# A change to a kernel

A Trainium2 kernel in Tile for eight cores. Each change is traced through the code before it is run; then its result is given, and at the end why.

## The inputs

From the reference program:

~~~python
D_MODEL = 1024
BATCH = 1
SEQ = 1024
DEPTH = 1
HEAD_DIM = 64
MIX_WIDTH = D_MODEL
ATTN_WIDTH = MIX_WIDTH // 2
FOURIER_WIDTH = MIX_WIDTH - ATTN_WIDTH
N_FOURIER_GROUPS = FOURIER_WIDTH // HEAD_DIM
N_Q_HEADS = ATTN_WIDTH // HEAD_DIM
Q_PER_KV = 4
N_KV_HEADS = N_Q_HEADS // Q_PER_KV
KV_WIDTH = N_KV_HEADS * HEAD_DIM
IN_PROJ_WIDTH = FOURIER_WIDTH + ATTN_WIDTH + 2 * KV_WIDTH
WINDOW = 128
BLOCK = 128
N_BUCKETS = 32
MAX_DISTANCE = 128
N_EXPERTS = 16
CAPACITY_FACTOR = 2
D_EXPERT = 1024
N_ADA = 6
EPS = 1e-6
kernel_name = "hybrid_fourier_window_gqa_ec_moe_block"
_drawn_inputs = setup_float32
def setup_float32(seed: int = 0) -> dict:
    key = jax.random.key(0)
    ks = jax.random.split(key, 18)
    f32 = jnp.float32
    nrm = lambda k, shape, s: jax.random.normal(k, shape, f32) * s
    L, D = DEPTH, D_MODEL
    return {
        "x": nrm(ks[0], (BATCH, SEQ, D), 1.0),
        "c": nrm(ks[1], (BATCH, D), 1.0),
        "rel_bias": nrm(ks[2], (N_BUCKETS, N_Q_HEADS), 0.5),
        "w_ada": nrm(ks[3], (L, D, N_ADA * D), 0.5 * D ** -0.5),
        "b_ada": nrm(ks[4], (L, N_ADA * D), 0.02),
        "norm_mix_g": 1.0 + nrm(ks[5], (L, D), 0.02),
        "norm_ffn_g": 1.0 + nrm(ks[6], (L, D), 0.02),
        "w_in": nrm(ks[7], (L, D, IN_PROJ_WIDTH), D ** -0.5),
        "w_fourier": nrm(ks[8], (L, N_FOURIER_GROUPS, HEAD_DIM, HEAD_DIM), HEAD_DIM ** -0.5),
        "b_fourier": nrm(ks[9], (L, N_FOURIER_GROUPS, HEAD_DIM), 0.02),
        "q_norm_g": 1.0 + nrm(ks[10], (L, HEAD_DIM), 0.02),
        "k_norm_g": 1.0 + nrm(ks[11], (L, HEAD_DIM), 0.02),
        "sink": nrm(ks[12], (L, N_Q_HEADS), 1.0),
        "w_out": nrm(ks[13], (L, MIX_WIDTH, D), MIX_WIDTH ** -0.5),
        "w_router": nrm(ks[14], (L, D, N_EXPERTS), D ** -0.5),
        "w_gate": nrm(ks[15], (L, N_EXPERTS, D, D_EXPERT), D ** -0.5),
        "w_up": nrm(ks[16], (L, N_EXPERTS, D, D_EXPERT), D ** -0.5),
        "w_down": nrm(ks[17], (L, N_EXPERTS, D_EXPERT, D), D_EXPERT ** -0.5),
    }
def setup_float32(seed=0):
    import zlib
    import numpy as np
    out = dict(_drawn_inputs(seed))
    spreads = {}
    factors = {'rel_bias': 4.848,
     'b_ada': 3.583,
     'norm_mix_g': 8.0,
     'norm_ffn_g': 8.0,
     'b_fourier': 8.0,
     'q_norm_g': 8.0,
     'k_norm_g': 8.0,
     'sink': 8.0}
    for name, (base, spread) in spreads.items():
        noise = np.random.default_rng([zlib.crc32(name.encode()), seed]).standard_normal(out[name].shape)
        drawn = base * np.exp(spread * noise) if base else spread * noise
        out[name] = __import__('jax').numpy.asarray(drawn.astype(out[name].dtype))
    for name, factor in factors.items():
        out[name] = (out[name] * factor).astype(out[name].dtype)
    return out
def setup_inputs():
    return {k: jnp.asarray(v).astype(jnp.bfloat16) for k, v in setup_float32(0).items()}
~~~

## The kernel

This version passes the check below. Parts that the changes do not touch are left out, as marked.

~~~python
import numpy as np
from concourse import bass, mybir
A = mybir.AluOpType
AF = mybir.ActivationFunctionType
AX = mybir.AxisListType
BF = mybir.dt.bfloat16
F16 = mybir.dt.float16
F32 = mybir.dt.float32
ALL8 = ("core_a", "core_b", "hbm")
NEG = -1e30
EPS = 1e-6
SYNC = mybir.DependencyInfo(mybir.DependencyClass.Sync, mybir.DependencyReason.DATA)
I32 = mybir.dt.int32
GROUP = [list(range(8))]
def input_shard_spec():
    return {
        "w_ada": (None, None, ALL8),
        "b_ada": (None, ALL8),
# ... lines 19 to 22 left out
def _constants():
# ... lines 24 to 26 left out
    cs = np.zeros((8, 128, 8, 256), np.float16)
    for r in range(8):
        for k in range(8):
            cs[r, :, k, :128] = cos[k * 128:(k + 1) * 128, r * 128:(r + 1) * 128]
            cs[r, :, k, 128:] = sin[k * 128:(k + 1) * 128, r * 128:(r + 1) * 128]
# ... lines 32 to 34 left out
    for h in range(2):
        s = slice(64 * h, 64 * h + 64)
# ... lines 37 to 44 left out
        else:
            bucket = int((first <= abs(rel)).sum()) - 1 + (16 if rel > 0 else 0)
            onehot[bucket, m] = 1
    edge = np.zeros((8, 2), np.float32)
    edge[0, 0] = NEG
    edge[7, 1] = NEG
    return cs.reshape(8, 128, 2048), dc, onehot, edge
def kernel(tc, ins, outs):
    nc = tc.nc
    out = outs[0]
    cs_np, dc_np, oh_np, edge_np = _constants()
    cs_d = nc.inline_tensor(cs_np, name="dft_cs")
    dc_d = nc.inline_tensor(dc_np, name="dft_ch")
    oh_d = nc.inline_tensor(oh_np, name="bucket_onehot")
    edge_d = nc.inline_tensor(edge_np, name="edge_mask")
    scr = nc.dram_tensor("bias_rows", [8, 512], BF)
    V, S, G, T, Y = nc.vector, nc.scalar, nc.gpsimd, nc.tensor, nc.sync
    def after(later, earlier):
        tc.add_manual_dep(later.ins, earlier.ins.name, SYNC, reason="keep the DMA engines free for an exchange")
        return later
    order = tc.manual_schedule(engines={mybir.EngineType.PE, mybir.EngineType.SP})
    with tc.sbuf_pool(name="keep", bufs=1) as keep, tc.psum_pool(name="ps", bufs=4) as pp, \
            tc.psum_pool(name="pt", bufs=2) as ptt, tc.psum_pool(name="ph", bufs=2) as phh, order:
        def bank(dt=F32):
            return pp.tile([128, 512 if dt == F32 else 1024], dt, name="ps")
        def tbank(dt=F32):
# ... lines 71 to 84 stand in the diff
        id16 = keep.tile([128, 128], F16, name="id16")
        idbf = keep.tile([128, 128], BF, name="idbf")
        id32 = keep.tile([128, 128], F32, name="id32")
        flip = keep.tile([128, 128], BF, name="flip")
        ltm = keep.tile([128, 128], F16, name="ltm")
        iota = keep.tile([128, 128], F16, name="iota")
        pidx = keep.tile([128, 1], F32, name="pidx")
# ... lines 92 to 97 stand in the diff
            G.affine_select(out=t[:], in_=t[:], compare_op=op, fill=0.0, base=base,
                            pattern=[[pattern_step, 128]], channel_multiplier=cm)
        one_cm = tc.sbuf_pool(name="one", bufs=1)
        rot_cm = tc.sbuf_pool(name="rot", bufs=3)
# ... lines 102 to 131 stand in the diff
            diag_like(flip, 1, -127, A.is_equal, 1)
            diag_like(id32, -1, 0, A.is_equal, 1)
            diag_like(ltm, 1, 0, A.is_gt, -1)
            G.iota(iota[:], pattern=[[1, 128]], base=0, channel_multiplier=0, allow_small_or_imprecise_dtypes=True)
# ... lines 136 to 141 stand in the diff
                S.activation(out=dst, in_=dst, func=AF.Exp, scale=-0.5)
            ce = one.tile([128, 8], F32, name="ce")
            V.tensor_scalar(out=ce[:], in0=c8[:], scalar1=-1.0, scalar2=80.0, op0=A.mult, op1=A.min)
            S.activation(out=ce[:], in_=ce[:], func=AF.Exp)
            V.tensor_scalar_add(ce[:], ce[:], 1.0)
            V.reciprocal(ce[:], ce[:])
            ca = one.tile([128, 8], F16, name="ca")
            V.tensor_tensor(out=ca[:], in0=ce[:], in1=c8[:], op=A.mult)
            mps = hbank()
            for k in range(8):
                for j in range(6):
                    T.matmul(mps[:, j:j + 1], lhsT=wada[:, k, j * 128:j * 128 + 128], rhs=ca[:, k:k + 1],
                             start=(k == 0 and j == 0), stop=False, skip_group_check=True)
            for j in range(6):
                T.matmul(mps[:, j:j + 1], lhsT=bada[:, j * 128:j * 128 + 128], rhs=ones16[0:1, 0:1], start=False, stop=(j == 5), skip_group_check=True)
            mod_me = one.tile([128, 6], F32, name="mod_me")
            gate1 = V.tensor_copy(mod_me[:], mps[:, 0:6])
            inc = cc.remote_dma_broadcast_einops(mod_all[:], mod_me[:], remote_sem=cc.sems[0], repeat="R p j -> S p R j")
            cc.wait_inc(cc.sems[0], inc, acquire=[mod_all[:]])
            bps = tbank()
            T.matmul(bps[0:8, :], lhsT=rb[:], rhs=oh[:], start=True, stop=True)
            S.copy(brow[:], bps[0:8, :])
# ... lines 164 to 172 stand in the diff
            Y.dma_start(out=sink[:], in_=ins["sink"][0].partition_broadcast(128))
            edge = one.tile([128, 2], F32, name="edge")
            Y.dma_start(out=edge[:], in_=edge_d[bass.ds(pid, 1), :].to_broadcast([128, 2]))
            dc = one.tile([128, 256], F16, name="dc")
            Y.dma_start(out=dc[:], in_=dc_d[:, :])
            wf = one.tile([128, 4, 128], BF, name="wf")
            V.memset(wf[:], 0.0)
            for h in range(2):
                Y.dma_start(out=wf[64 * h:64 * h + 64, :, 64 * h:64 * h + 64],
# ... lines 182 to 187 stand in the diff
            V.tensor_copy(vec[:], sps[:, 0:32])
            qk_g = one.tile([128, 1], F32, name="qk_g")
            V.scalar_tensor_tensor(out=qk_g[:], in0=vec[:, 20:21], scalar=0.125, in1=vec[:, 21:22], op0=A.mult, op1=A.mult)
            xss = one.tile([128, 3], F32, name="xss")
            xrs = one.tile([128, 3], F32, name="xrs")
            dg = one.tile([128, 3, 128], F16, name="dg")
            xnT = one.tile([128, 8, 384], F16, name="xnT")
            hT = one.tile([128, 8, 384], F16, name="hT")
            for t in (1, 0, 2):
                junk = rot.tile([128, 1024], BF, name="junk")
                S.activation(out=junk[:], in_=xt[:, t], func=AF.Square, accum_out=xss[:, t:t + 1])
                rsqrt(xrs[:, t:t + 1], xss[:, t:t + 1], 1.0 / 1024)
                V.tensor_scalar(out=dg[:, t], in0=id16[:], scalar1=xrs[:, t:t + 1], scalar2=None, op0=A.mult)
                for half in range(2):
                    tps = bank()
                    for i in range(4):
                        d = half * 4 + i
                        T.matmul(tps[:, i * 128:(i + 1) * 128], lhsT=xt[:, t, d * 128:(d + 1) * 128], rhs=dg[:, t], start=True, stop=True)
                    dst = xnT[:, half * 4:half * 4 + 4, t * 128:(t + 1) * 128]
                    if half == 0:
                        V.tensor_copy(dst, tps[:].rearrange("p (a b) -> p a b", a=4))
                    else:
                        S.copy(dst, tps[:].rearrange("p (a b) -> p a b", a=4))
# ... lines 211 to 268 stand in the diff
            for ct in range(4):
                fps = tbank()
                T.matmul(fps[:, 0:128], lhsT=dc[:, 0:128], rhs=wf[:, ct], start=True, stop=True)
                T.matmul(fps[:, 128:256], lhsT=dc[:, 128:256], rhs=wf[:, ct], start=True, stop=True)
                S.copy(ab[:, ct], fps[:, 0:256])
            mx = one.tile([128, 8], F32, name="mx")
            nm = one.tile([128, 8], F32, name="nm")
            den = one.tile([128, 8], F32, name="den")
            yps = hbank()
# ... lines 278 to 284 stand in the diff
                lo = slice(64 * kv, 64 * kv + 64)
                lps = bank()
                T.matmul(lps[:, 0:384], lhsT=flip[:], rhs=bias[:, h], start=True, stop=False)
# ... lines 288 to 294 stand in the diff
                lo = slice(64 * kv, 64 * kv + 64)
# ... lines 296 to 302 stand in the diff
                    V.tensor_copy(pT[:], ptp[:, 0:384])
                return pT, lo
# ... lines 305 to 334 stand in the diff
            g1b = one.tile([128, 1024], F32, name="g1b")
            for dst, base in ((g1b, 16), (g2b, 40)):
                for half in range(2):
                    gps = bank()
                    for i in range(4):
                        col = base + half * 4 + i
                        T.matmul(gps[:, i * 128:(i + 1) * 128], lhsT=mod16[:, col:col + 1].to_broadcast([128, 128]), rhs=id16[:], start=True, stop=True)
# ... lines 342 to 348 stand in the diff
            V.tensor_tensor(out=den[:], in0=den[:], in1=sk[:], op=A.add)
            V.reciprocal(den[:], den[:])
# ... lines 351 to 417 stand in the diff
                        gate3 = V.tensor_copy(arow[e][:, half * 512:(half + 1) * 512], aps[:])
            wd = [two.tile([128, 8, 1024], BF, name=f"wd{e}") for e in range(2)]
            wu[1] = two.tile([128, 8, 1024], BF, name="wu1")
            for w, name, e in ((wu, "w_up", 0), (wg, "w_gate", 1), (wu, "w_up", 1)):
                src = ins[name][0, e].rearrange("(k p) f -> p k f", p=128)
                for q in range(4):
                    after(Y.dma_start(out=w[e][:, 2 * q:2 * q + 2], in_=src[:, 2 * q:2 * q + 2]), gate3)
            for c in range(4):
                for e in range(2):
                    src = ins["w_down"][0, e].rearrange("(k p) f -> p k f", p=128)
                    Y.dma_start(out=wd[e][:, :, c * 256:(c + 1) * 256], in_=src[:, :, c * 256:(c + 1) * 256])
            rkp = hbank()
            first = True
            def count(lhs, col, weight):
# ... lines 432 to 443 stand in the diff
                for e in range(2):
# ... lines 445 to 461 stand in the diff
                for J in range(8):
                    count(eqs[e][:, J], e * 8 + J, ones16[:, 0:1])
            rank = two.tile([128, 2, 8], F32, name="rank")
            V.tensor_scalar(out=rank[:].rearrange("p e j -> p (e j)"), in0=rkp[:, 0:16], scalar1=64.0 * n_sign, scalar2=None, op0=A.add)
# ... lines 466 to 478 stand in the diff
                for i in range(4):
                    f = half * 4 + i
                    for d in range(8):
                        T.matmul(ps[:, i * 128:(i + 1) * 128], lhsT=w[e][:, d, f * 128:(f + 1) * 128], rhs=xT[:, d, e * 128:(e + 1) * 128], start=(d == 0), stop=(d == 7))
                return ps
            pT = [two.tile([128, 1024], BF, name=f"pickT{e}") for e in range(2)]
            for e in range(2):
                sgs = []
                for half in range(2):
                    gp = project(wg, e, half)
                    sg = rot2.tile([128, 512], F32, name="sg")
                    S.activation(out=sg[:], in_=gp[:], func=AF.Silu)
                    sgs.append(sg)
                for half in range(2):
                    rps2 = tbank()
                    for i in range(4):
                        J = half * 4 + i
                        T.transpose(rps2[:, i * 128:(i + 1) * 128], rank[:, e, J:J + 1].to_broadcast([128, 128]), id32[:])
                    sl = slice(half * 512, half * 512 + 512)
                    V.scalar_tensor_tensor(out=pT[e][:, sl], in0=rps2[:], scalar=pidx[:], in1=arow[e][:, sl], op0=A.is_equal, op1=A.mult)
                for half in range(2):
                    up = project(wu, e, half)
                    V.tensor_tensor(out=act[e][:, half * 4:half * 4 + 4].rearrange("p a b -> p (a b)"), in0=sgs[half][:], in1=up[:], op=A.mult)
            recv = keep.tile([128, 4, 8, 256], BF, name="wg0")
            out_all = keep.tile([128, 4, 8, 256], BF, name="wu0")
            parts = {}
            with tc.collective(replica_groups=GROUP, shared_outs=[recv[:], out_all[:]], sems=8) as cc:
                def down(c):
                    sl = slice(c * 256, c * 256 + 256)
                    yp = bank()
                    ysb = rot2.tile([128, 2, 256], BF, name="ysb")
                    for e in range(2):
                        for f in range(8):
                            T.matmul(yp[:, e * 256:(e + 1) * 256], lhsT=act[e][:, f], rhs=wd[e][:, f, sl], start=(f == 0), stop=(f == 7))
                    S.copy(ysb[:, 0], yp[:, 0:256])
                    V.tensor_copy(ysb[:, 1], yp[:, 256:512])
                    part = two.tile([128, 8, 256], BF, name=f"part{c}")
                    for jj in range(4):
                        pps = bank() if jj % 2 else tbank()
                        for k in range(2):
                            J = jj * 2 + k
                            for e in range(2):
                                T.matmul(pps[:, k * 256:(k + 1) * 256], lhsT=pT[e][:, J * 128:(J + 1) * 128], rhs=ysb[:, e], start=(e == 0), stop=(e == 1))
                        dst = part[:, 2 * jj:2 * jj + 2].rearrange("p a b -> p (a b)")
                        if jj % 2:
                            S.copy(dst, pps[:])
                        else:
                            V.tensor_copy(dst, pps[:])
                    inc = cc.remote_dma_broadcast_einops(recv[:, c], part[:], remote_sem=cc.sems[c], rearrange="R p S c -> S p R c")
                    cc.wait_inc(cc.sems[c], inc, acquire=[recv[:, c]])
                def finish(c):
                    sl = slice(c * 256, c * 256 + 256)
                    fps = hbank()
                    for R in range(8):
                        T.matmul(fps[:, 0:256], lhsT=idbf[:], rhs=recv[:, c, R], start=(R == 0), stop=(R == 7))
                    tmp = rot2.tile([128, 256], F32, name="tmp")
                    fin = rot2.tile([128, 256], BF, name="fin")
                    V.tensor_tensor(out=tmp[:], in0=fps[:, 0:256], in1=g2b[:, sl], op=A.mult)
                    V.tensor_tensor(out=fin[:], in0=tmp[:], in1=x1[:, sl], op=A.add)
                    inc = cc.remote_dma_broadcast_einops(out_all[:, c], fin[:], remote_sem=cc.sems[4 + c], repeat="R p c -> S p R c")
                    cc.wait_inc(cc.sems[4 + c], inc, acquire=[out_all[:, c]])
                    Y.dma_start(out=out[0].rearrange("(r p) c -> p r c", p=128)[:, :, sl], in_=out_all[:, c])
# ... lines 541 to 548 left out
~~~

## The check

Each version is built for the chip and then run in the instruction-level simulator with its race detector on. The run must end, and the outputs must be finite and agree with the reference within bounds. A version can fail by a data race, a semaphore race, a deadlock, NaN or inf, wrong values, a read of memory that it has not written, or a refusal by the build. The simulator fills memory that was never written with NaN and refuses most reads of bytes that still belong to an earlier tile. Tile gives a tile its slot at its first write; tiles of one tag take their slots in the order in which the code first writes them, while other ready work may be reordered; a deadlock over slots is found when the kernel is built. The race detector takes semaphore waits and drains, with what follows from them, as order. Queue order serves between TensorE's matmuls and transposes, except in the row-tile case below; on another engine it does not order a compute instruction's write after an earlier compute instruction's read, whatever the distance. It also counts as data races, when nothing orders them, two engines on one PSUM bank and 32-partition quadrant, reads included; two matmuls from different row tiles of one tiling mode into one bank and quadrant; and two Pool instructions in which different Q7 cores both read or both write the same 16 partitions, the cores being counted from each operand's start partition. A wait on an engine's compute instruction covers its earlier compute instructions. Most reads of SBUF or PSUM bytes last written under another tensor's name are refused, padding included.

## Change 1, to the kernel above

~~~diff
--- before.py
+++ after.py
@@ -71,14 +71,12 @@
             return ptt.tile([128, 512 if dt == F32 else 1024], dt, name="pt")
         def hbank(dt=F32):
             return phh.tile([128, 512 if dt == F32 else 1024], dt, name="ph")
-        S.preload_act_table_set("natural_log_exp_and_others")
-        pid = Y.partition_id()
         wg = [keep.tile([128, 8, 1024], BF, name=f"wg{e}") for e in range(2)]
         wu = [keep.tile([128, 8, 1024], BF, name="wu0"), None]
         xn_all = [keep.tile([128, 8, 256], F16, name=f"xn_all{c}") for c in range(4)]
         x1 = keep.tile([128, 1024], F32, name="x1")
         g2b = keep.tile([128, 1024], F32, name="g2b")
-        aff_r = keep.tile([128, 8, 2], F32, name="aff_r")
+        aff_r = keep.tile([128, 8, 3], F32, name="aff_r")
         mod_all = keep.tile([128, 8, 6], F32, name="mod_all")
         u_all = keep.tile([128, 8, 512], F16, name="u_all")
         G2 = keep.tile([128, 8], F32, name="G2")
@@ -92,6 +90,7 @@
         eps = keep.tile([128, 1], F32, name="eps")
         ones16 = keep.tile([128, 8], F16, name="ones16")
         half16 = keep.tile([128, 1], F16, name="half16")
+        code = keep.tile([128, 8, 2], I32, name="code")
         mod = mod_all[:].rearrange("p r j -> p (r j)")
         def diag_like(t, pattern_step, base, op, cm):
             V.memset(t[:], 1.0)
@@ -102,30 +101,30 @@
         with tc.collective(replica_groups=GROUP, shared_outs=[mod_all[:], u_all[:], aff_r[:]] + [t[:] for t in xn_all], sems=7) as cc, \
                 one_cm as one, rot_cm as rot:
             c8 = one.tile([128, 8], BF, name="c8")
-            Y.dma_start(out=c8[:], in_=ins["c"][0].rearrange("(p k) -> p k", p=128))
+            S.dma_start(out=c8[:], in_=ins["c"][0].rearrange("(p k) -> p k", p=128))
             wada = one.tile([128, 8, 768], BF, name="wada")
             w_ada = ins["w_ada"][0].rearrange("(p k) e -> p k e", p=128)
             for q in range(4):
                 Y.dma_start(out=wada[:, 2 * q:2 * q + 2], in_=w_ada[:, 2 * q:2 * q + 2])
+            pid = Y.partition_id()
+            S.preload_act_table_set("natural_log_exp_and_others")
             bada = one.tile([1, 768], BF, name="bada")
-            Y.dma_start(out=bada[:], in_=ins["b_ada"][:, :])
+            S.dma_start(out=bada[:], in_=ins["b_ada"][:, :])
             rb = one.tile([33, 8], BF, name="rb")
             V.memset(rb[32:33], NEG)
-            Y.dma_start(out=rb[0:32], in_=ins["rel_bias"][:, :])
+            S.dma_start(out=rb[0:32], in_=ins["rel_bias"][:, :])
             oh = one.tile([33, 512], F16, name="oh")
-            Y.dma_start(out=oh[:], in_=oh_d[:, :])
+            S.dma_start(out=oh[:], in_=oh_d[:, :])
             xt = one.tile([128, 3, 1024], BF, name="xt")
-            Y.dma_start(out=xt[:, 1], in_=ins["x"][0, bass.ds(pid * 128, 128), :])
+            for t, shift in ((1, 0), (0, 7), (2, 1)):
+                Y.dma_start(out=xt[:, t], in_=ins["x"][0, bass.ds(((pid + shift) % 8) * 128, 128), :])
             small = one.tile([32, 128], BF, name="small")
             V.memset(small[:], 0.0)
-            Y.dma_start(out=small[0:8], in_=ins["norm_mix_g"][0].rearrange("(k p) -> k p", p=128))
-            Y.dma_start(out=small[8:16], in_=ins["norm_ffn_g"][0].rearrange("(k p) -> k p", p=128))
-            Y.dma_start(out=small[16:20], in_=ins["b_fourier"][0].rearrange("(k g) d -> k (g d)", g=2))
-            for h in range(2):
-                Y.dma_start(out=small[20:21, 64 * h:64 * h + 64], in_=ins["q_norm_g"][:, :])
-                Y.dma_start(out=small[21:22, 64 * h:64 * h + 64], in_=ins["k_norm_g"][:, :])
-            Y.dma_start(out=xt[:, 0], in_=ins["x"][0, bass.ds(((pid + 7) % 8) * 128, 128), :])
-            Y.dma_start(out=xt[:, 2], in_=ins["x"][0, bass.ds(((pid + 1) % 8) * 128, 128), :])
+            S.dma_start(out=small[0:8], in_=ins["norm_mix_g"][0].rearrange("(k p) -> k p", p=128))
+            S.dma_start(out=small[8:16], in_=ins["norm_ffn_g"][0].rearrange("(k p) -> k p", p=128))
+            S.dma_start(out=small[16:20], in_=ins["b_fourier"][0].rearrange("(k g) d -> k (g d)", g=2))
+            for row, name in ((20, "q_norm_g"), (21, "k_norm_g")):
+                S.dma_start(out=small[row:row + 1].rearrange("o (h c) -> o h c", h=2), in_=ins[name][:, :].unsqueeze(1).to_broadcast([1, 2, 64]))
             brow = one.tile([8, 512], BF, name="brow")
             diag_like(id16, -1, 0, A.is_equal, 1)
             diag_like(idbf, -1, 0, A.is_equal, 1)
@@ -136,6 +135,8 @@
             G.iota(pidx[:], pattern=[[0, 1]], base=0, channel_multiplier=1, allow_small_or_imprecise_dtypes=True)
             V.memset(ones16[:], 1.0)
             V.memset(half16[:], 0.5)
+            for R in range(8):
+                V.memset(code[:, R], 2 * (7 - R))
             V.memset(eps[:], EPS)
             def rsqrt(dst, src, scale):
                 S.activation(out=dst, in_=src, func=AF.Ln, scale=scale, bias=eps[:])
@@ -164,9 +165,8 @@
             Y.dma_start(out=scr[:, :], in_=brow[:])
             win = one.tile([128, 8, 1280], BF, name="win")
             w_in = ins["w_in"][0].rearrange("(k p) e -> p k e", p=128)
-            after(Y.dma_start(out=win[:, :, 1024:1280], in_=w_in[:, :, 1024:1280]), gate1)
-            Y.dma_start(out=win[:, :, 512:1024], in_=w_in[:, :, 512:1024])
-            Y.dma_start(out=win[:, :, 0:512], in_=w_in[:, :, 0:512])
+            for q in range(4):
+                after(Y.dma_start(out=win[:, 2 * q:2 * q + 2], in_=w_in[:, 2 * q:2 * q + 2]), gate1)
             bias = one.tile([128, 8, 384], BF, name="bias")
             Y.dma_start(out=bias[:], in_=bass.AP(scr[:, :].tensor, 0, [[1, 128], [512, 8], [1, 384]]))
             sink = one.tile([128, 8], BF, name="sink")
@@ -182,6 +182,8 @@
                             in_=ins["w_fourier"][0].rearrange("(k g) c d -> g c k d", g=2)[h])
             wr = one.tile([128, 8, 16], BF, name="wr")
             Y.dma_start(out=wr[:], in_=ins["w_router"][0].rearrange("(k p) e -> p k e", p=128))
+            cs = one.tile([128, 8, 256], F16, name="cs")
+            Y.dma_start(out=cs[:].rearrange("p k c -> p (k c)"), in_=cs_d[bass.ds(pid, 1), :, :].rearrange("o p c -> (o p) c"))
             sps = tbank(BF)
             T.transpose(sps[:, 0:32], small[:], idbf[0:32, 0:32])
             vec = one.tile([128, 32], F32, name="vec")
@@ -211,58 +213,55 @@
             G1 = one.tile([128, 8], F32, name="G1")
             V.scalar_tensor_tensor(out=G1[:], in0=mod[:, 8:16], scalar=1.0, in1=vec[:, 0:8], op0=A.add, op1=A.mult)
             for d in range(8):
-                V.tensor_scalar(out=hT[:, d], in0=xnT[:, d], scalar1=G1[:, d:d + 1], scalar2=mod[:, d:d + 1], op0=A.mult, op1=A.add)
+                if d % 2:
+                    S.activation(out=hT[:, d], in_=xnT[:, d], func=AF.Identity, scale=G1[:, d:d + 1], bias=mod[:, d:d + 1])
+                else:
+                    V.tensor_scalar(out=hT[:, d], in0=xnT[:, d], scalar1=G1[:, d:d + 1], scalar2=mod[:, d:d + 1], op0=A.mult, op1=A.add)
             V.scalar_tensor_tensor(out=G2[:], in0=mod[:, 32:40], scalar=1.0, in1=vec[:, 8:16], op0=A.add, op1=A.mult)
             mod16 = one.tile([128, 48], F16, name="mod16")
             V.tensor_copy(mod16[:], mod)
             v_sb = one.tile([128, 3, 128], F16, name="v_sb")
             kT = one.tile([128, 384], F16, name="kT")
-            kss = one.tile([128, 6], F32, name="kss")
+            kss = one.tile([128, 14], F32, name="kss")
             kn = one.tile([128, 3, 128], F16, name="kn")
             kbank = [bank(), bank()]
-            for t in range(3):
-                kps = kbank[t // 2][:, (t % 2) * 256:(t % 2) * 256 + 256]
-                for d in range(8):
-                    T.matmul(kps, lhsT=hT[:, d, t * 128:(t + 1) * 128], rhs=win[:, d, 1024:1280], start=(d == 0), stop=(d == 7))
-            qps = bank()
+            qps, ups = bank(), bank()
             for d in range(8):
+                for t in range(3):
+                    T.matmul(kbank[t // 2][:, (t % 2) * 256:(t % 2) * 256 + 256], lhsT=hT[:, d, t * 128:(t + 1) * 128], rhs=win[:, d, 1024:1280],
+                             start=(d == 0 and t != 1), stop=(d == 7), skip_group_check=True)
                 T.matmul(qps[:], lhsT=hT[:, d, 128:256], rhs=win[:, d, 512:1024], start=(d == 0), stop=(d == 7))
+                T.matmul(ups[:], lhsT=hT[:, d, 128:256], rhs=win[:, d, 0:512], start=(d == 0), stop=(d == 7))
+            sqk = one.tile([128, 3, 128], F32, name="sqk")
+            sqq = one.tile([128, 512], F32, name="sqq")
+            u_me = one.tile([128, 512], F16, name="u_me")
+            ksrc = [kbank[b][:].rearrange("p (t c) -> p t c", t=2) for b in range(2)]
+            S.square(sqk[:, 0:2], ksrc[0][:, :, 0:128])
+            S.square(sqk[:, 2:3], ksrc[1][:, 0:1, 0:128])
+            S.square(sqq[:], qps[:])
+            V.tensor_copy(u_me[:], ups[:])
+            V.tensor_reduce(out=kss[:, 0:6], in_=sqk[:].rearrange("p t (h c) -> p (t h) c", c=64), op=A.add, axis=AX.X)
+            V.tensor_reduce(out=kss[:, 6:14], in_=sqq[:].rearrange("p (h c) -> p h c", h=8), op=A.add, axis=AX.X)
+            rsqrt(kss[:, 0:6], kss[:, 0:6], 1.0 / 64)
+            rsqrt(kss[:, 6:14], kss[:, 6:14], 1.0 / 64)
+            inc = cc.remote_dma_broadcast_einops(u_all[:], u_me[:], remote_sem=cc.sems[1], repeat="R p c -> S p R c")
+            cc.wait_inc(cc.sems[1], inc, acquire=[u_all[:]])
             for b, n in ((0, 2), (1, 1)):
-                src = kbank[b][:].rearrange("p (t c) -> p t c", t=2)[:, 0:n]
-                kk = src[:, :, 0:128]
-                sq = rot.tile([128, 512], F32, name="sq")
-                S.square(sq[:, 0:n * 128].rearrange("p (t c) -> p t c", t=n), kk)
-                ss = kss[:, 4 * b:4 * b + 2 * n]
-                V.tensor_reduce(out=ss, in_=sq[:, 0:n * 128].rearrange("p (h c) -> p h c", c=64), op=A.add, axis=AX.X)
-                rsqrt(ss, ss, 1.0 / 64)
-                for t in range(n):
-                    V.tensor_tensor(out=kn[:, 2 * b + t].rearrange("p (h c) -> p h c", h=2), in0=src[:, t, 0:128].rearrange("p (h c) -> p h c", h=2),
-                                    in1=ss[:, 2 * t:2 * t + 2].unsqueeze(2).to_broadcast([128, 2, 64]), op=A.mult)
-                S.copy(v_sb[:, 2 * b:2 * b + n], src[:, :, 128:256])
-            sq = rot.tile([128, 512], F32, name="sq")
-            S.square(sq[:], qps[:])
-            qss = one.tile([128, 8], F32, name="qss")
-            V.tensor_reduce(out=qss[:], in_=sq[:].rearrange("p (h c) -> p h c", h=8), op=A.add, axis=AX.X)
-            rsqrt(qss[:], qss[:], 1.0 / 64)
-            qpair = one.tile([128, 4, 2, 64], F16, name="qpair")
-            V.tensor_tensor(out=qpair[:].rearrange("p i k c -> p k i c"), in0=qps[:].rearrange("p (k i c) -> p k i c", k=2, i=4),
-                            in1=qss[:].rearrange("p (k i) -> p k i", k=2).unsqueeze(3).to_broadcast([128, 2, 4, 64]), op=A.mult)
+                V.tensor_tensor(out=kn[:, 2 * b:2 * b + n].rearrange("p t (h c) -> p t h c", h=2), in0=ksrc[b][:, 0:n, 0:128].rearrange("p t (h c) -> p t h c", h=2),
+                                in1=kss[:, 4 * b:4 * b + 2 * n].rearrange("p (t h) -> p t h", t=n).unsqueeze(3).to_broadcast([128, n, 2, 64]), op=A.mult)
+                S.copy(v_sb[:, 2 * b:2 * b + n], ksrc[b][:, 0:n, 128:256])
             ktp = tbank(F16)
             for t in range(3):
                 T.transpose(ktp[:, t * 128:(t + 1) * 128], kn[:, t], id16[:])
-            V.tensor_copy(kT[:], ktp[:, 0:384])
+            S.copy(kT[:], ktp[:, 0:384])
+            qpair = one.tile([128, 4, 2, 64], F16, name="qpair")
+            V.tensor_tensor(out=qpair[:].rearrange("p i k c -> p k i c"), in0=qps[:].rearrange("p (k i c) -> p k i c", k=2, i=4),
+                            in1=kss[:, 6:14].rearrange("p (k i) -> p k i", k=2).unsqueeze(3).to_broadcast([128, 2, 4, 64]), op=A.mult)
             qT = one.tile([128, 4, 128], F16, name="qT")
             qtp = tbank(F16)
             for i in range(4):
                 T.transpose(qtp[:, i * 128:(i + 1) * 128], qpair[:, i].rearrange("p k c -> p (k c)"), id16[:])
             V.tensor_scalar(out=qT[:], in0=qtp[:, 0:512].rearrange("p (i q) -> p i q", i=4), scalar1=qk_g[:], scalar2=None, op0=A.mult)
-            u_me = one.tile([128, 512], F16, name="u_me")
-            ups = bank()
-            for d in range(8):
-                T.matmul(ups[:], lhsT=hT[:, d, 128:256], rhs=win[:, d, 0:512], start=(d == 0), stop=(d == 7))
-            S.copy(u_me[:], ups[:])
-            inc = cc.remote_dma_broadcast_einops(u_all[:], u_me[:], remote_sem=cc.sems[1], repeat="R p c -> S p R c")
-            cc.wait_inc(cc.sems[1], inc, acquire=[u_all[:]])
             V.tensor_scalar(out=bias[:, :, 0:128], in0=bias[:, :, 0:128], scalar1=edge[:, 0:1], scalar2=None, op0=A.add)
             V.tensor_scalar(out=bias[:, :, 256:384], in0=bias[:, :, 256:384], scalar1=edge[:, 1:2], scalar2=None, op0=A.add)
             ab = one.tile([128, 4, 256], F16, name="ab")
@@ -278,7 +277,6 @@
             prs, lpss = {}, {}
             yT = one.tile([128, 8, 128], F16, name="yT")
             cu = one.tile([128, 4, 256], F16, name="cu")
-            cs = one.tile([128, 8, 256], F16, name="cs")
             gates = {}
             def logits(h):
                 kv, i = h // 4, h % 4
@@ -288,7 +286,7 @@
                 T.matmul(lps[:, 0:384], lhsT=qT[lo, i], rhs=kT[lo, :], start=False, stop=True)
                 gates[h] = V.tensor_reduce(out=mx[:, h:h + 1], in_=lps[:, 0:384], op=A.max, axis=AX.X)
                 V.tensor_scalar(out=nm[:, h:h + 1], in0=mx[:, h:h + 1], scalar1=sink[:, h:h + 1], scalar2=-1.0, op0=A.max, op1=A.mult)
-                prs[h] = rot.tile([128, 384], F16, name="pr")
+                prs[h] = rot.tile([128, 384], F16, name="pr", bufs=5)
                 S.activation(out=prs[h][:], in_=lps[:, 0:384], func=AF.Exp, bias=nm[:, h:h + 1], accum_out=den[:, h:h + 1])
             def weigh(h):
                 kv = h // 4
@@ -296,7 +294,7 @@
                 ptp = tbank(F16)
                 for t in range(3):
                     T.transpose(ptp[:, t * 128:(t + 1) * 128], prs[h][:, t * 128:(t + 1) * 128], id16[:])
-                pT = rot.tile([128, 384], F16, name="pT")
+                pT = rot.tile([128, 384], F16, name="pT", bufs=4)
                 if h % 2:
                     S.copy(pT[:], ptp[:, 0:384])
                 else:
@@ -305,30 +303,30 @@
             def mix(h, pT, lo):
                 for t in range(3):
                     T.matmul(yps[:, h * 64:(h + 1) * 64], lhsT=pT[:, t * 128:(t + 1) * 128], rhs=v_sb[:, t, lo], start=(t == 0), stop=(t == 2))
+            dbanks = {}
             def fourier(ct):
-                dps = hbank()
+                if ct % 2 == 0:
+                    dbanks[ct // 2] = hbank()
+                dps = dbanks[ct // 2][:, (ct % 2) * 256:(ct % 2) * 256 + 256]
                 for r in range(8):
-                    T.matmul(dps[:, 0:256], lhsT=u_all[:, r, ct * 128:(ct + 1) * 128], rhs=cs[:, r], start=(r == 0), stop=(r == 7))
-                S.copy(cu[:, ct], dps[:, 0:256])
-                yfp = dps[:, 256:384]
-                T.matmul(yfp, lhsT=ab[:, ct, 0:128], rhs=cu[:, ct, 0:128], start=True, stop=False)
-                T.matmul(yfp, lhsT=ab[:, ct, 128:256], rhs=cu[:, ct, 128:256], start=False, stop=True)
-                V.tensor_scalar(out=yT[:, ct], in0=yfp, scalar1=vec[:, 16 + ct:17 + ct], scalar2=None, op0=A.add)
+                    T.matmul(dps, lhsT=u_all[:, r, ct * 128:(ct + 1) * 128], rhs=cs[:, r], start=(r == 0), stop=(r == 7))
+                if ct % 2:
+                    S.copy(cu[:, ct - 1:ct + 1], dbanks[ct // 2][:].rearrange("p (a b) -> p a b", a=2))
             held = {}
-            for h in range(11):
+            for h in range(13):
                 if h < 8:
                     logits(h)
-                if 0 <= h - 2 < 8:
-                    held[h - 2] = weigh(h - 2)
                 if 0 <= h - 3 < 8:
-                    mix(h - 3, *held[h - 3])
+                    held[h - 3] = weigh(h - 3)
+                if 0 <= h - 5 < 8:
+                    mix(h - 5, *held[h - 5])
+                if h in (6, 7, 8, 9):
+                    fourier(h - 6)
                 if h == 1:
-                    after(Y.dma_start(out=cs[:].rearrange("p k c -> p (k c)"),
-                                      in_=cs_d[bass.ds(pid, 1), :, :].rearrange("o p c -> (o p) c")), gates[0])
                     wout = one.tile([128, 8, 1024], BF, name="wout")
                     w_out = ins["w_out"][0].rearrange("(k p) e -> p k e", p=128)
                     for q in range(4):
-                        Y.dma_start(out=wout[:, 2 * q:2 * q + 2], in_=w_out[:, 2 * q:2 * q + 2])
+                        after(Y.dma_start(out=wout[:, 2 * q:2 * q + 2], in_=w_out[:, 2 * q:2 * q + 2]), gates[0])
                     gsrc = ins["w_gate"][0, 0].rearrange("(k p) f -> p k f", p=128)
                     for q in range(4):
                         after(Y.dma_start(out=wg[0][:, 2 * q:2 * q + 2], in_=gsrc[:, 2 * q:2 * q + 2]), gates[0])
@@ -342,7 +340,6 @@
                     S.copy(dst[:, half * 512:(half + 1) * 512], gps[:])
             wrs = one.tile([128, 8, 16], F16, name="wrs")
             V.tensor_tensor(out=wrs[:], in0=wr[:], in1=G2[:].unsqueeze(2).to_broadcast([128, 8, 16]), op=A.mult)
-            rps = tbank()
             sk = one.tile([128, 8], F32, name="sk")
             V.tensor_tensor(out=sk[:], in0=sink[:], in1=nm[:], op=A.add)
             S.activation(out=sk[:], in_=sk[:], func=AF.Exp)
@@ -351,67 +348,87 @@
             ya = one.tile([128, 512], F16, name="ya")
             V.tensor_tensor(out=ya[:].rearrange("p (h c) -> p h c", h=8), in0=yps[:].rearrange("p (h c) -> p h c", h=8),
                             in1=den[:].unsqueeze(2).to_broadcast([128, 8, 64]), op=A.mult)
-            for ct in range(2):
-                fourier(ct)
+            fps = tbank()
+            for ct in range(4):
+                yfp = fps[:, ct * 128:(ct + 1) * 128]
+                T.matmul(yfp, lhsT=ab[:, ct, 0:128], rhs=cu[:, ct, 0:128], start=True, stop=False)
+                T.matmul(yfp, lhsT=ab[:, ct, 128:256], rhs=cu[:, ct, 128:256], start=False, stop=True)
+            V.tensor_tensor(out=yT[:, 0:4], in0=fps[:].rearrange("p (a b) -> p a b", a=4), in1=vec[:, 16:20].unsqueeze(2).to_broadcast([128, 4, 128]), op=A.add)
             ytp = tbank(F16)
             for i in range(4):
                 T.transpose(ytp[:, i * 128:(i + 1) * 128], ya[:, i * 128:(i + 1) * 128], id16[:])
-            V.tensor_copy(yT[:, 4:8], ytp[:, 0:512].rearrange("p (i q) -> p i q", i=4))
-            for ct in range(2, 4):
-                fourier(ct)
-            xss2 = one.tile([128, 2], F32, name="xss2")
-            for half in range(2):
-                sl = slice(half * 512, half * 512 + 512)
+            S.copy(yT[:, 4:8], ytp[:, 0:512].rearrange("p (i q) -> p i q", i=4))
+            bps2 = hbank()
+            for d in range(8):
+                T.matmul(bps2[:, 0:16], lhsT=mod16[:, 24 + d:25 + d].to_broadcast([128, 128]), rhs=wr[:, d], start=(d == 0), stop=(d == 7))
+            rbase = one.tile([128, 16], F32, name="rbase")
+            V.tensor_copy(rbase[:], bps2[:, 0:16])
+            xss2 = one.tile([128, 4], F32, name="xss2")
+            x1h = one.tile([128, 1024], F16, name="x1h")
+            xtp = tbank(F16)
+            xn2T = one.tile([128, 1024], F16, name="xn2T")
+            rps = hbank()
+            def send(c):
+                inc = cc.remote_dma_broadcast_einops(xn_all[c][:], x1h[:, c * 256:(c + 1) * 256], remote_sem=cc.sems[3 + c], repeat="R p c -> S p R c")
+                cc.wait_inc(cc.sems[3 + c], inc, acquire=[xn_all[c][:]])
+            def turn(c):
+                for d in (2 * c, 2 * c + 1):
+                    T.transpose(xtp[:, d * 128:(d + 1) * 128], x1h[:, d * 128:(d + 1) * 128], id16[:])
+                if c % 2:
+                    sl = slice((c - 1) * 256, (c + 1) * 256)
+                    V.tensor_copy(xn2T[:, sl], xtp[:, sl])
+            for c in range(4):
+                sl = slice(c * 256, c * 256 + 256)
                 ops = bank()
-                for ct in (4, 5, 6, 7, 0, 1, 2, 3):
-                    T.matmul(ops[:], lhsT=yT[:, ct], rhs=wout[:, ct, sl], start=(ct == 4), stop=(ct == 3))
-                V.tensor_tensor(out=x1[:, sl], in0=ops[:], in1=g1b[:, sl], op=A.mult)
+                for ct in (0, 1, 2, 3, 4, 5, 6, 7):
+                    T.matmul(ops[:, 0:256], lhsT=yT[:, ct], rhs=wout[:, ct, sl], start=(ct == 0), stop=(ct == 7))
+                V.tensor_tensor(out=x1[:, sl], in0=ops[:, 0:256], in1=g1b[:, sl], op=A.mult)
                 V.tensor_tensor(out=x1[:, sl], in0=x1[:, sl], in1=xt[:, 1, sl], op=A.add)
+                S.activation(out=x1h[:, sl], in_=x1[:, sl], func=AF.Copy, scale=xrs[:, 1:2])
                 junk = rot.tile([128, 1024], BF, name="junk")
-                S.activation(out=junk[:, 0:512], in_=x1[:, sl], func=AF.Square, accum_out=xss2[:, half:half + 1])
+                S.activation(out=junk[:, 0:256], in_=x1h[:, sl], func=AF.Square, accum_out=xss2[:, c:c + 1])
+                if c < 2:
+                    send(c)
+                if c:
+                    turn(c - 1)
+            turn(3)
+            for d in range(8):
+                T.matmul(rps[:, 0:16], lhsT=xn2T[:, d * 128:(d + 1) * 128], rhs=wrs[:, d], start=(d == 0), stop=(d == 7))
             ss2 = one.tile([128, 1], F32, name="ss2")
-            V.tensor_tensor(out=ss2[:], in0=xss2[:, 0:1], in1=xss2[:, 1:2], op=A.add)
-            rsqrt(ss2[:], ss2[:], 1.0 / 1024)
-            xn = one.tile([128, 1024], F16, name="xn")
-            V.tensor_scalar(out=xn[:, 0:512], in0=x1[:, 0:512], scalar1=ss2[:], scalar2=None, op0=A.mult)
-            S.activation(out=xn[:, 512:1024], in_=x1[:, 512:1024], func=AF.Copy, scale=ss2[:])
-            for d in range(8):
-                T.matmul(rps[:, 0:16], lhsT=mod16[:, 24 + d:25 + d].to_broadcast([128, 128]), rhs=wr[:, d], start=(d == 0), stop=False)
-            xtp = tbank(F16)
-            for d in range(8):
-                T.transpose(xtp[:, d * 128:(d + 1) * 128], xn[:, d * 128:(d + 1) * 128], id16[:])
-            xn2T = one.tile([128, 1024], F16, name="xn2T")
-            V.tensor_copy(xn2T[:, 0:512], xtp[:, 0:512])
-            S.copy(xn2T[:, 512:1024], xtp[:, 512:1024])
-            for d in range(8):
-                T.matmul(rps[:, 0:16], lhsT=xn2T[:, d * 128:(d + 1) * 128], rhs=wrs[:, d], start=False, stop=(d == 7))
+            eps2 = one.tile([128, 1], F32, name="eps2")
+            V.scalar_tensor_tensor(out=eps2[:], in0=xrs[:, 1:2], scalar=EPS, in1=xrs[:, 1:2], op0=A.mult, op1=A.mult)
+            V.tensor_reduce(out=ss2[:], in_=xss2[:], op=A.add, axis=AX.X)
+            S.activation(out=ss2[:], in_=ss2[:], func=AF.Ln, scale=1.0 / 1024, bias=eps2[:])
+            S.activation(out=ss2[:], in_=ss2[:], func=AF.Exp, scale=-0.5)
             rmx = one.tile([128, 1], F32, name="rmx")
             rsum = one.tile([128, 1], F32, name="rsum")
+            lg = one.tile([128, 16], F32, name="lg")
             aff = one.tile([128, 16], F32, name="aff")
-            V.tensor_reduce(out=rmx[:], in_=rps[:, 0:16], op=A.max, axis=AX.X)
+            pay = one.tile([128, 8, 3], F32, name="pay")
+            V.tensor_copy(pay[:, :, 2], ss2[:].to_broadcast([128, 8]))
+            V.scalar_tensor_tensor(out=lg[:], in0=rps[:, 0:16], scalar=ss2[:], in1=rbase[:], op0=A.mult, op1=A.add)
+            V.tensor_reduce(out=rmx[:], in_=lg[:], op=A.max, axis=AX.X)
             V.tensor_scalar(out=rmx[:], in0=rmx[:], scalar1=-1.0, scalar2=None, op0=A.mult)
-            S.activation(out=aff[:], in_=rps[:, 0:16], func=AF.Exp, bias=rmx[:], accum_out=rsum[:])
+            S.activation(out=aff[:], in_=lg[:], func=AF.Exp, bias=rmx[:], accum_out=rsum[:])
             V.reciprocal(rsum[:], rsum[:])
-            V.tensor_scalar(out=aff[:], in0=aff[:], scalar1=rsum[:], scalar2=1e-30, op0=A.mult, op1=A.max)
-            key = one.tile([128, 16], F32, name="key")
-            V.tensor_single_scalar(out=key[:].bitcast(I32), in_=aff[:].bitcast(I32), scalar=-4, op=A.bitwise_and)
-            inc = cc.remote_dma_broadcast_einops(aff_r[:], key[:].rearrange("p (s e) -> p s e", s=8), remote_sem=cc.sems[2], rearrange="R p S e -> S p R e")
+            V.tensor_scalar(out=pay[:, :, 0:2], in0=aff[:].rearrange("p (s e) -> p s e", s=8), scalar1=rsum[:], scalar2=1e-30, op0=A.mult, op1=A.max)
+            inc = cc.remote_dma_broadcast_einops(aff_r[:], pay[:], remote_sem=cc.sems[2], rearrange="R p S e -> S p R e")
             cc.wait_inc(cc.sems[2], inc, acquire=[aff_r[:]])
-            for c in range(4):
-                inc = cc.remote_dma_broadcast_einops(xn_all[c][:], xn[:, c * 256:(c + 1) * 256], remote_sem=cc.sems[3 + c], repeat="R p c -> S p R c")
-                cc.wait_inc(cc.sems[3 + c], inc, acquire=[xn_all[c][:]])
+            send(2)
+            send(3)
         with tc.sbuf_pool(name="two", bufs=1, reuse_waits="tile") as two, tc.sbuf_pool(name="rot2", bufs=3, reuse_waits="tile") as rot2:
-            khi = two.tile([128, 8, 2], F32, name="khi")
-            khi2 = two.tile([128, 8, 2], F32, name="khi2")
-            V.tensor_single_scalar(out=khi[:].bitcast(I32), in_=aff_r[:].bitcast(I32), scalar=1, op=A.bitwise_or)
-            V.tensor_single_scalar(out=khi2[:].bitcast(I32), in_=aff_r[:].bitcast(I32), scalar=2, op=A.bitwise_or)
+            masks = [two.tile([128, 1024], F16, name=f"mask{i}") for i in range(8)]
+            key = two.tile([128, 8, 2], F32, name="key")
+            key1 = two.tile([128, 8, 2], F32, name="key1")
+            V.scalar_tensor_tensor(out=key[:].bitcast(I32), in0=aff_r[:, :, 0:2].bitcast(I32), scalar=-16, in1=code[:], op0=A.bitwise_and, op1=A.bitwise_or)
+            V.tensor_single_scalar(out=key1[:].bitcast(I32), in_=key[:].bitcast(I32), scalar=1, op=A.bitwise_or)
             arow = [two.tile([128, 1024], F32, name=f"arow{e}") for e in range(2)]
             for e in range(2):
                 for half in range(2):
                     aps = bank()
                     for i in range(4):
                         R = half * 4 + i
-                        T.transpose(aps[:, i * 128:(i + 1) * 128], khi[:, R, e:e + 1].to_broadcast([128, 128]), id32[:])
+                        T.transpose(aps[:, i * 128:(i + 1) * 128], key1[:, R, e:e + 1].to_broadcast([128, 128]), id32[:])
                     if half:
                         S.copy(arow[e][:, half * 512:(half + 1) * 512], aps[:])
                     else:
@@ -432,12 +449,6 @@
                 nonlocal first
                 T.matmul(rkp[:, col:col + 1], lhsT=lhs, rhs=weight, start=first, stop=False, skip_group_check=True)
                 first = False
-            eqs = []
-            for e in range(2):
-                eq = two.tile([128, 8, 128], F16, name=f"eq{e}")
-                V.tensor_tensor(out=eq[:], in0=arow[e][:].rearrange("p (j c) -> p j c", j=8), in1=khi[:, :, e:e + 1].to_broadcast([128, 8, 128]), op=A.is_equal)
-                G.tensor_tensor(out=eq[:], in0=eq[:], in1=ltm[:].unsqueeze(1).to_broadcast([128, 8, 128]), op=A.mult)
-                eqs.append(eq)
             n_sign = 3
             tiles = []
             for i in range(5):
@@ -445,17 +456,18 @@
                     tiles.append((e, i, False))
                     if i < n_sign:
                         tiles.append((e, 7 - i, True))
+            eqs = [two.tile([128, 8, 128], F16, name=f"eq{e}") for e in range(2)]
+            turns = {True: 0, False: 0}
+            for e in range(2):
+                for R in range(8):
+                    G.scalar_tensor_tensor(out=eqs[e][:, R], in0=arow[e][:, R * 128:(R + 1) * 128], scalar=key1[:, R, e:e + 1], in1=ltm[:], op0=A.is_equal, op1=A.mult)
             for e, R, signs in tiles:
-                near, far = slice(0, (R + 1) * 128), slice((R + 1) * 128, 1024)
+                m = masks[turns[signs] % 4 + (4 if signs else 0)]
+                turns[signs] += 1
                 if signs:
-                    m = rot2.tile([128, 1024], F16, name="sgn")
-                    S.activation(out=m[:, near], in_=arow[e][:, near], func=AF.Sign, scale=-1.0, bias=aff_r[:, R, e:e + 1])
-                    if R < 7:
-                        S.activation(out=m[:, far], in_=arow[e][:, far], func=AF.Sign, scale=-1.0, bias=khi2[:, R, e:e + 1])
+                    S.activation(out=m[:], in_=arow[e][:], func=AF.Sign, scale=-1.0, bias=key[:, R, e:e + 1])
                 else:
-                    m = rot2.tile([128, 1024], F16, name="cmp")
-                    V.tensor_scalar(out=m[:, near], in0=arow[e][:, near], scalar1=khi[:, R, e:e + 1], scalar2=None, op0=A.is_lt)
-                    V.tensor_scalar(out=m[:, far], in0=arow[e][:, far], scalar1=khi[:, R, e:e + 1], scalar2=None, op0=A.is_le)
+                    V.tensor_scalar(out=m[:], in0=arow[e][:], scalar1=key[:, R, e:e + 1], scalar2=None, op0=A.is_lt)
                 for J in range(8):
                     count(m[:, J * 128:(J + 1) * 128], e * 8 + J, half16[:] if signs else ones16[:, 0:1])
             for e in range(2):
@@ -466,13 +478,23 @@
             pick = two.tile([128, 8, 2, 128], F16, name="pick")
             for J in range(8):
                 for e in range(2):
-                    V.tensor_scalar(out=pick[:, J, e], in0=iota[:], scalar1=rank[:, e, J:J + 1], scalar2=None, op0=A.is_equal)
+                    V.tensor_scalar(out=pick[:, J, e], in0=iota[:], scalar1=rank[:, e, J:J + 1], scalar2=aff_r[:, J, 2:3], op0=A.is_equal, op1=A.mult)
             xT = two.tile([128, 8, 256], F16, name="xT")
+            gbank = [bank() for _ in range(4)]
+            def gather(J, d):
+                T.matmul(gbank[d // 2][:, (d % 2) * 256:(d % 2) * 256 + 256], lhsT=xn_all[d // 2][:, J, (d % 2) * 128:(d % 2) * 128 + 128],
+                         rhs=pick[:, J].rearrange("p e s -> p (e s)"), start=(J == 0 and d % 2 == 0), stop=(J == 7), skip_group_check=True)
+            for J in range(6):
+                for d in range(8):
+                    gather(J, d)
             for d in range(8):
-                gps = bank()
-                for J in range(8):
-                    T.matmul(gps[:, 0:256], lhsT=xn_all[d // 2][:, J, (d % 2) * 128:(d % 2) * 128 + 128], rhs=pick[:, J].rearrange("p e s -> p (e s)"), start=(J == 0), stop=(J == 7))
-                V.tensor_scalar(out=xT[:, d], in0=gps[:, 0:256], scalar1=G2[:, d:d + 1], scalar2=mod[:, 24 + d:25 + d], op0=A.mult, op1=A.add)
+                gather(6, d)
+                gather(7, d)
+                src = gbank[d // 2][:, (d % 2) * 256:(d % 2) * 256 + 256]
+                if d % 2:
+                    S.activation(out=xT[:, d], in_=src, func=AF.Identity, scale=G2[:, d:d + 1], bias=mod[:, 24 + d:25 + d])
+                else:
+                    V.tensor_scalar(out=xT[:, d], in0=src, scalar1=G2[:, d:d + 1], scalar2=mod[:, 24 + d:25 + d], op0=A.mult, op1=A.add)
             act = [two.tile([128, 8, 128], BF, name=f"act{e}") for e in range(2)]
             def project(w, e, half):
                 ps = bank()
~~~

### Trace

1. Hunks in order.
- Setup: preload and `pid` move down; `aff_r` becomes [128,8,3]; `code` I32 joins `keep`.
- Loads: small ones move to `S.dma_start`; `xt` loads in one loop; q/k gains load by broadcast.
- `code` memsets. `win` loads in four k-slices after `gate1`. `cs` loads earlier.
- `hT` splits over V and S. K, Q, U projections interleave in four `ps` banks; new `sqk`, `sqq`, `kss` [128,14].
- Attention: `pr` bufs=5, `pT` bufs=4, deeper skew; `fourier` in the loop, two `ct` per `ph` bank.
- Tail: Fourier channel stage in `fps`; `rbase`; output projection in four chunks; `x1h` is sent before its norm; `pay` carries `ss2`; sends are reordered.
- Routing: `key`, `key1`, eight `masks`, Pool `scalar_tensor_tensor`, `pick` scaled by `aff_r[:, J, 2:3]`, gather in four held banks.

2. Loads. Does anything use `pid` before it is set? SP takes program order; `pid` follows four `wada` DMAs and precedes `xt`, `edge` and `cs`. Rows: t=1 shift 0, t=0 shift 7, t=2 shift 1, the same three blocks as before. `small[20:21]` viewed [1,2,64] takes a [1,1,64] source broadcast to [1,2,64]; rows 20 and 21 get the same bytes as the removed four DMAs. The memset of `small` and these writes touch one tile, and Tile tracks that.

3. Projection flags. `start=(d == 0 and t != 1)`: at d=0, t=0 clears bank kbank[0] and writes columns 0:256; t=1 without start finds clear bits in 256:512 and overwrites, as the Trainium skill says of a later group on disjoint columns. t=2 starts kbank[1]. At d=4 all accumulate; d=7 ends. kbank[0], kbank[1], `qps`, `ups` take exactly the four `ps` slots, first written in creation order, and `tps` users precede them on PE. Next use is `logits(0)`, which waits on readers that need no further `ps` slot. No cycle.

4. Norm indices. `sqk` reduces to (t h): columns 0..5; b=0 uses 0:4, b=1 uses 4:6. Queries use 6:14. `ksrc[1][:, 0:1, 0:128]` reads only written columns. The [128,n,2,64] operands have three free dims, like the existing `qpair` shape [128,2,4,64]; one PSUM input, one SBUF input. Legal.

5. Attention slots. h=0: logits(0). h=3: weigh(0). h=5: logits(5) needs a sixth `pr`, and slot 0 was last read at weigh(0); mix(0) runs. h=7: weigh(4) needs the fifth `pT`, freed by mix(0). h=12: mix(7). `ph`: `yps` is first written at h=5 and `dbanks[0]` at h=6, and the latter is copied after fourier(1) at h=7; `dbanks[1]` at h=8 takes that slot, since `yps` stays live. PE order never asks for a slot whose release lies later on PE.

6. `fourier` flags: ct=1 at r=0 clears the bits of ct=0's columns, yet that group already ended, and clearing touches bits, not data. `S.copy(cu[:, ct - 1:ct + 1], ...)` moves [128,2,256]. `fps` holds four complete groups of 128 columns; the bias `vec[:, 16:20]` broadcasts per ct. `cs` has its writer on SP well before.

7. Deferred norm. x1h = x1·r, r = `xrs[:, 1:2]`. `ss2` = (mean(x1h²) + EPS·r²)^-1/2, so x1h·ss2 = x1/sqrt(mean(x1²)+EPS). `lg` = `rps`·ss2 + `rbase`, with `rbase` the shift term and `wrs` holding G2: the same logits. All four `xss2` columns are written (c=0..3) before the reduce.

8. `xtp`: turn(0) writes columns 0:256, turn(1) 256:512, V copies 0:512; turn(2) then writes the same bank while V may read. Tile serialises two engines on one bank within a tensor. `ph`: `bps2` and `rps` follow `yps` and `dbanks[1]`, both released. `pt`: `fps`, `ytp`, `xtp` in order, the third after `yT[:, 0:4]`.

9. Sends. Semaphores 0,1,2,3..6 stay distinct, one increment stream each; order is xn0, xn1, aff, xn2, xn3 on every core, so no core waits for a send that another issues behind the same wait. `pay` columns 0:2 and 2 are both written; `aff_r[:, R]` is full.

10. Ranking. key = aff with its low four bits cleared, OR 2·(7−R); key1 = key|1. With a tie between R=2 (code 10) and R=5 (code 4), key of R=2 exceeds key1 of R=5, counted; the reverse is not. Same tile: key1 > key, not counted, and `eqs`·`ltm` (j>p) adds the earlier ones. Sign never sees 0: three sign tiles per expert (R=7,6,5) yield count−64 each, and `64.0 * n_sign` restores 192. Comparison tiles cover R=0..4. Values ≥1e-30 keep differences normal. Four lost bits are a relative 2^-19 at most on the gate.

11. Is the immediate `scalar=-16` in the V `scalar_tensor_tensor` a bit pattern? The Trainium skill's scalar-operand page says an instruction immediate is fp32, but in raw-bit mode it is a raw 32-bit pattern and not converted. The parent used −4 with `tensor_single_scalar`, another builder; how this builder encodes −16 is not printed. If it were −16.0 the mask would be 0xC1800000 and ranks would be wrong. This stays a residual risk. `code` is I32, each R written before use. Whether the Pool form of `scalar_tensor_tensor` is accepted the Trainium skill does not say; its operands are all SBUF.

12. Masks. The comparison branch has ten turns over slots 0..3, the sign branch six over 4..7. Each write covers all 1024 columns of a named tile, and rewriting at turn 4 waits on PE readers through the tile's history; the counts use every column.

13. Space, bytes per partition. Second phase: `keep` 84,224; `two` = 16,384 masks + 128 keys + 8,192 arow + 32,768 wd + 16,384 wu1 + 4,096 eq + 64 rank + 4,096 pick + 4,096 xT + 4,096 act + 4,096 pT + 16,384 part = 110,784; `rot2` = 6,144+3,072+3,072+1,536 = 13,824. Sum 208,832 against about 212,800. First phase: `one` about 110,100, `rot` 13,056, `keep` 84,224: about 207,400. Both fit.

14. Gather. `gbank` holds all four `ps` slots; no other `bank()` is written until `project`. J=0: d=0 clears, d=1 overwrites clear bits, likewise d=2,3. Last: gather(6,0), gather(7,0), V reads; gather(6,1) to the same bank waits by bank tracking; d=7 ends on S. Pick rows carry ss2 of token p from core J, matching xn_all[:, J]. Two F32 pointer scalars in `pick` share a dtype.

15. Weighing: no definite fault follows. The riskiest new access is the gather into shared banks, closed by `start=(J == 0 and d % 2 == 0)`; the residual doubts are the builder's handling of `scalar=-16` (wrong values or refusal) and the Pool instruction. The forecast is that the version will pass.

Verdict before the run: it passes the check (chance of passing: 70 in 100).

### Result

The version was refused by the build.

~~~text
ValueError: I-878: Engine Pool is invalid for TensorScalarPtr instruction. Must be DVE. A scalar_tensor_tensor runs only on the Vector engine (DVE), and the compiler refuses the program. Use nc.vector.scalar_tensor_tensor
~~~

## Trying a fix

Step 11 already doubted the Pool form: the message's TensorScalarPtr on Engine Pool is `G.scalar_tensor_tensor(out=eqs[e][:, R], ...)`, the only such call printed on `G`. The repair tried here keeps its operands and operations and issues it from `V`, where every other printed `scalar_tensor_tensor` runs.

~~~diff
--- before.py
+++ after.py
@@ -461,5 +461,5 @@
             for e in range(2):
                 for R in range(8):
-                    G.scalar_tensor_tensor(out=eqs[e][:, R], in0=arow[e][:, R * 128:(R + 1) * 128], scalar=key1[:, R, e:e + 1], in1=ltm[:], op0=A.is_equal, op1=A.mult)
+                    V.scalar_tensor_tensor(out=eqs[e][:, R], in0=arow[e][:, R * 128:(R + 1) * 128], scalar=key1[:, R, e:e + 1], in1=ltm[:], op0=A.is_equal, op1=A.mult)
             for e, R, signs in tiles:
                 m = masks[turns[signs] % 4 + (4 if signs else 0)]
~~~

The refused instruction now has the engine that the message demands, with unchanged operands, all in SBUF from partition 0. It takes no new slot or space; the sixteen products still precede their counts, and Tile adds the waits. What remains is what the refusal may have hidden, chiefly how `scalar=-16` is encoded in the `key` line, and any race in the reordered first phase. A pass is more likely than not. Chance of passing: 72 in 100.

The patched version passed the check.

The run confirms that this instruction on `V` is accepted and that the whole passes; no hunk was tested alone, and the patched version was not run on a chip. The patch cures the fault. It gives up Pool's share of the tie work: all 16 fused products now run on `V`. The removed pair, a compare on `V` and a multiply on `G`, fed from `key1`, might have been kept instead; that repair was not run.

## Why change 1 failed

The deciding rule comes from the message: the engine that issues the fused instruction decides, wherever its operands lie. Before the change, the tie tiles were safe because the work was split into `V.tensor_tensor(... op=A.is_equal)` and `G.tensor_tensor(... op=A.mult)`, so Pool was given only the plain two-input multiply. Values, slots and order play no part.

On a chip. The build refuses this version, so no program exists and nothing reaches a chip.

The trace in hindsight. Step 11 reached the place but left it open, and step 15 carried it only as a residual doubt. Step 15 named the gather the riskiest new access, yet its lines stand unchanged in the patched version; the false step was to forecast a pass while the engine of the Pool instruction was still unsettled.

The printed code gave a warning, though no proof. In the lines shown, Pool has `affine_select`, `iota` and `tensor_tensor` before the change, and no fused instruction.

Step 11 spent its weight on `scalar=-16`. That line also stands in the patched version, so the doubt is not borne out by the check.

Step 9 closed the sends by arguing over which wait stands before which send. By default `cc.wait_inc` executes nothing and holds no engine; this core's later uses of the acquired buffers wait. The conclusion survives, for another reason.

To carry over. When a change fuses two instructions into a `scalar_tensor_tensor`, check the engine it is issued on: the build accepts it only on the Vector engine, whatever memory its operands are in.
